# A change to a kernel

A Trainium2 kernel in raw Bass. Each change is traced through the code before it is run; then its result is given, and at the end why.

## The inputs

From the reference program:

~~~python
D_MODEL = 1024
BATCH = 1
SEQ = 512
DEPTH = 2
N_MIXERS = 2
HEAD_DIM_A = 64
DIL_GROUPS = ((128, 1), (512, 4), (2048, 16))
HEADS_PER_GROUP_A = 6
N_HEADS_A = HEADS_PER_GROUP_A * len(DIL_GROUPS)
WIDTH_A = N_HEADS_A * HEAD_DIM_A
N_BUCKETS = 32
T5_MAX_DISTANCE = 1024
N_HEADS_B = 16
QK_NOPE_DIM = 64
QK_ROPE_DIM = 32
V_HEAD_DIM = 64
Q_LORA_RANK = 256
KV_LORA_RANK = 128
WIDTH_B = N_HEADS_B * V_HEAD_DIM
IN_B = Q_LORA_RANK + KV_LORA_RANK + QK_ROPE_DIM + WIDTH_B
ROPE_THETA = 10000.0
Q_BLOCK = 128
DEPTH_A = (DEPTH + N_MIXERS - 1) // N_MIXERS
DEPTH_B = DEPTH // N_MIXERS
DEEPNORM_ALPHA = (2.0 * DEPTH) ** 0.25
DEEPNORM_BETA = (8.0 * DEPTH) ** -0.25
LN_EPS = 1e-5
RMS_EPS = 1e-6
NEG_INF = -1e30
N_META = 16
D_RNN = D_MODEL
LRU_HEADS = 16
LRU_HEAD_DIM = D_RNN // LRU_HEADS
CONV_A = 4
LRU_C = 8.0
D_CONV = D_MODEL
CONV_B = 3
N_GROUPS = 4
EXPERTS_PER_GROUP = 8
N_EXPERTS = N_GROUPS * EXPERTS_PER_GROUP
TOP_K = 2
D_EXPERT = D_MODEL // 2
BLK = 128
def setup_inputs(seed=0):
    out = dict(first_inputs(seed))
    for name, value in second_inputs(seed + 1).items():
        if name != "x":
            out[name + "_2"] = value
    return out
def setup_inputs(seed=0):
    import zlib
    import numpy as np
    out = dict(_drawn_inputs(seed))
    spreads = {}
    factors = {'c': 2.848,
     'rel_bias': 8.0,
     'ada_b': 8.0,
     'a_w_in': 4.845,
     'a_w_out': 6.33,
     'b_w_in': 2.958,
     'b_q_norm': 8.0,
     'b_w_uq': 8.0,
     'b_kv_norm': 8.0,
     'b_w_out': 2.967,
     'lru_conv_b_2': 3.353,
     'lru_b_a_2': 41.419,
     'lru_b_i_2': 21.352,
     'moe_b_group_2': 5.532,
     'moe_b_expert_2': 17.858}
    for name, (base, spread) in spreads.items():
        noise = np.random.default_rng([zlib.crc32(name.encode()), seed]).standard_normal(out[name].shape)
        drawn = base * np.exp(spread * noise) if base else spread * noise
        out[name] = __import__('jax').numpy.asarray(drawn.astype(out[name].dtype))
    for name, factor in factors.items():
        out[name] = (out[name] * factor).astype(out[name].dtype)
    return out
~~~

## The kernel

This version passes the check below. Parts that the changes do not touch are left out, as marked.

~~~python
# ... lines 1 to 3 stand in the diff
from concourse import mybir
F32 = mybir.dt.float32
BF16 = mybir.dt.bfloat16
I32 = mybir.dt.int32
U32 = mybir.dt.uint32
ALU = mybir.AluOpType
ACT = mybir.ActivationFunctionType
AX = mybir.AxisListType
P = 128
D = 1024
DC = D // P
S = 512
NT = S // P
META = 16
TM = META + S
GROUPS = 3
HPG = 6
HD = 64
WA = GROUPS * HPG * HD
GW = HPG * HD
# ... lines 24 to 33 left out
NE = 32
# ... lines 35 to 39 left out
HEAVY = 7
FIXED = 2
NBS = NE + HEAVY
NPR = (NBS + 1) // 2
NOVER = 16
NBLK = NBS + NOVER
EMPTY = 1 << 12
ALPHA = 4.0 ** 0.25
# ... lines 48 to 55 stand in the diff
    large = exact + (np.log(np.maximum(n, 1).astype(np.float32) / np.float32(exact)) / np.float32(np.log(1024 / exact))
                     * (half - exact)).astype(np.int32)
    return np.where(rel > 0, half, 0) + np.where(n < exact, n, np.minimum(large, half - 1))
def constants():
    d = 255 - np.arange(2 * 256)
    sel = np.zeros((NB + 1, GROUPS, 512), np.float32)
    for g, dil in enumerate(DILS):
# ... lines 63 to 69 left out
    heads = np.zeros((HPG, GC, P), np.float32)
# ... lines 71 to 74 left out
    ang = np.arange(S, dtype=np.float32)[:, None] * inv[None, :]
# ... lines 76 to 81 left out
def expert_stream(l):
    out = [("expert", l, (e, w)) for e in range(FIXED) for w in range(2)] + [("expert", l, (e, 2)) for e in range(FIXED)]
    for e in range(FIXED, NE):
        out += [("expert", l, (e, w)) for w in range(2)] + [("expert", l, (e - 1, 2))] * (e > FIXED)
    return out + [("expert", l, (NE - 1, 2))]
def plan_slabs():
    out = [("ada", 0, s) for s in FIRST_MODS]
    for g in range(GROUPS):
# ... lines 90 to 94 left out
    out += [("win_a", 0, (3, g)) for g in range(GROUPS)]
# ... lines 96 to 100 left out
    out += [("sc_in", 0, (t, h)) for h in range(2) for t in (1, 2, 0)] + [("sc_out", 0, s) for s in range(2)]
    out += expert_stream(1)
    return out
STREAM = plan_slabs()
# ... lines 105 to 115 stand in the diff
        prev.append(last.get(s))
        use.append(1 if prev[-1] is None else use[prev[-1]] + 1)
# ... lines 118 to 124 stand in the diff
               ("b_i", 8), ("lam", 8)):
    PROWS[_n] = _at
    _at += _k
NROWS = _at
# ... lines 129 to 134 left out
    return [NE - FIXED + s if s < FIXED else HEAVY_AT.index(s) if s in HEAVY_AT else next(light) for s in range(NE)]
RANK = expert_ranks()
def expert_blocks():
    return [(s, RANK[s] + min(RANK[s], HEAVY) + i) for s in range(NE) for i in range(1 + (RANK[s] < HEAVY))]
# ... lines 139 to 144 stand in the diff
    after = [[order[i - 1]] if i else [] for i in range(len(order))]
    if hold:
        after[1:4] = [], [order[0]], [order[1], order[2]]
    return after
# ... lines 149 to 180 left out
for _i, (_l, _s) in enumerate(LATE_MODS):
# ... lines 182 to 185 left out
for _g in range(2):
    FILL_A[33 + _g] += [f"negmax{_g}", f"den{_g}"]
JOBS = plan_jobs()
JOB = {n: i for i, n in enumerate(JOBS)}
assert len(JOB) == len(JOBS)
OUT = {n: i for i, n in enumerate(n for n in JOBS if n[:3] == "out")}
UNITS_A = [(0, 2 * c + i, n) for c in range(GC) for n in range(NT) for i in range(2)] + \
    [(g, h, None) for g in (1, 2) for h in range(HPG)]
# ... lines 194 to 199 left out
def build(nc, a, out):
    with ExitStack() as ctx:
        def sb(name, shape, dt=F32):
            return ctx.enter_context(nc.sbuf_tensor(name, shape, dt))
# ... lines 204 to 212 stand in the diff
        ones_h = sb("ones_h", [P, P], BF16)
        cols = sb("cols", [P, LN0 + LNROWS])
        csilu = sb("csilu", [P, 2, DC])
        fold1 = csilu
        mod = sb("mod", [P, 2, 24])
# ... lines 218 to 245 stand in the diff
        bias12 = [at(R0 + 11520 + 768 * g, HPG * P).rearrange("p (h j) -> p h j", j=P) for g in range(2)]
        scores_sb = [at(R0 + 13056 + 512 * i, 512) for i in range(3)]
        pt_a = [at(4608, 512), at(R0 + 14592, 512), lnp[:, 1, 0:512], lnp[:, 1, 512:D]]
        x_first = at(qkv_at[1], NT * D).rearrange("p (t d) -> p t d", d=D)
        q_g = [at(qkv_at[g % 2], GC * S).rearrange("p (c t) -> p c t", t=S) for g in range(GROUPS)]
        k_g = [at(qkv_at[g % 2] + 1536, GC * S).rearrange("p (c t) -> p c t", t=S) for g in range(GROUPS)]
        v_g = [at(qkv_at[g % 2] + 3072, NT * GW).rearrange("p (t f) -> p t f", f=GW) for g in range(GROUPS)]
        sg_a = at(qkv_at[1], 9 * S).rearrange("p (c t) -> p c t", t=S)
        rows_m = at(R0 + 9216, 3 * S).rearrange("p (g t) -> p g t", t=S)
        rows_d = at(R0 + 10752, 3 * S).rearrange("p (g t) -> p g t", t=S)
        rows_t = at(R0 + 12288, S)
        rows_s = at(R0 + 12800, S)
        vB = at(0, NT * D).rearrange("p (t f) -> p t f", f=D)
        sgB = at(R0, DC * S).rearrange("p (c t) -> p c t", t=S)
        qB = [at(R0 + 4096 + 512 * i, S) for i in range(4)]
        kB = [at(R0 + 8192 + 512 * i, S) for i in range(4)]
        q_swap = at(R0 + 10240, S)
        krB = at(R0 + 6144, S)
        latB = at(R0 + 6656, 3 * S).rearrange("p (c t) -> p c t", t=S)
        rot = at(R0 + 11264, 2 * S).rearrange("p (c t) -> p c t", t=S)
        tmp_b = [at(R0 + 12288, S), at(R0 + 12800, S)]
        pt_b = [at(4096, 512), at(R0 + 14592, 512), at(4608, 512), at(R0 + 10752, 512)]
        oT_b = HT[:, :, META:TM]
        yT = at(R0, DC * TM).rearrange("p (c t) -> p c t", t=TM)
        sT = at(R0 + 4224, 2 * TM).rearrange("p (c t) -> p c t", t=TM)
        gx = at(R0 + 5280, 2 * TM).rearrange("p (c t) -> p c t", t=TM)
        root = at(R0 + 6336, 2 * TM).rearrange("p (c t) -> p c t", t=TM)
        wa_bd = at(R0 + 7392, 4 * P).rearrange("p (t i f) -> p t i f", t=2, i=2)
        upad = at(R0 + 12672, TM + 3)
        tA = at(R0 + 13204, TM)
        tB = at(R0 + 13732, TM)
        xcs = [at(R0 + 8192 + TM * i, TM) for i in range(2)]
        NC_ = S + 2
# ... lines 279 to 295 stand in the diff
        tq = at(RT + 640, 5 * NE).rearrange("p (t n) -> p t n", n=NE)
        ohb = at(RT + 800, 80).bitcast(BF16).rearrange("p (t n) -> p t n", n=NE)
        g8 = at(RT + 880, 40).rearrange("p (t n) -> p t n", n=8)
        e8 = at(RT + 920, 40).rearrange("p (t n) -> p t n", n=8)
        gi8 = at(RT + 960, 40).bitcast(U32).rearrange("p (t n) -> p t n", n=8)
# ... lines 301 to 320 stand in the diff
        part_no = at(R0 + 15170, 1)
        ovf = at(RT + 1250, NOVER + 1)
        prow = at(R0, P)
        prow2 = at(R0 + 128, P)
        brow = at(R0 + 256, 1536).rearrange("p (g i) -> p g i", g=3)
        bsel = at(R0 + 1792, 1536).rearrange("p (g i) -> p g i", g=3)
# ... lines 327 to 333 stand in the diff
        bvec = dram("bias_vectors", [HPG, 3, 512])
        x1_d = dram("x1_rows", [S, D])
        h_d = [dram(f"h_rows{l}", [(TM, S)[l], D]) for l in range(2)]
        ya_d = [dram(f"assignment_rows{l}", [2 * (TM, S)[l], D]) for l in range(2)]
        ya_half = [y.rearrange("r (h d) -> (r h) d", h=2) for y in ya_d]
        slab_landed = [sem(f"slab_landed{i}") for i in range(SLABS)]
        proj_done = sem("proj_done")
        proj_free = [sem(f"proj_free{i}") for i in range(2)]
# ... lines 342 to 347 stand in the diff
        csilu_ready, mod_row, mod_sum = sem("csilu_ready"), sem("mod_row"), sem("mod_sum")
        diag_ready = sem("diag_ready")
        turned = sem("turned")
        turn_copied = [sem(f"turn_copied{h}") for h in range(2)]
# ... lines 352 to 355 left out
        factors_ready, yT_ready, silu_ready = sem("factors_ready"), sem("yT_ready"), sem("silu_ready")
# ... lines 357 to 363 left out
        route_ready = sem("route_ready")
        fac_in, fac_exp = sem("fac_in"), sem("fac_exp")
        s_ready, root_ready = sem("s_ready"), sem("root_ready")
        lam_a, lam_b = sem("lam_a"), sem("lam_b")
# ... lines 368 to 374 stand in the diff
        zg_ready, gate_done = sem("zg_ready"), sem("gate_done")
        yo_sent = [sem(f"yo_sent{i}") for i in range(2)]
        yin_in = [sem(f"yin_in{t}") for t in range(5)]
        alpha_done, scale_ready = sem("alpha_done"), sem("scale_ready")
        comb_done, squares_ready = sem("comb_done"), sem("squares_ready")
        ov = [{n: sem(f"over_{n}{l}") for n in ("w", "x", "xt", "xc", "g", "t", "z", "hs", "tg", "h", "y", "yo", "out")}
              for l in range(2)]
# ... lines 382 to 388 stand in the diff
            return slice(0, META) if tile == 4 else slice(META + P * tile, META + P * (tile + 1))
        def rows_of(tile):
            return META if tile == 4 else P
        LN_TILES = [(l, t) for l, ts in ((0, range(4)), (1, range(4)), (2, (4, 0, 1, 2, 3)), (3, (4, 0, 1, 2, 3)),
                                         (4, range(4)), (5, range(4))) for t in ts]
        LN = {k: i for i, k in enumerate(LN_TILES)}
# ... lines 395 to 398 left out
        COMBINED = {k: i for i, k in enumerate(k for k in LN_TILES if k[0] in (3, 5))}
        TURNED = {k: i for i, k in enumerate((k, t) for k in range(6) for t in (((4,) if 2 <= k <= 4 else ()) + (0, 1, 2, 3)))}
# ... lines 401 to 415 left out
        def pair_rows(j):
            return P if 2 * j + 1 < NBS else CAP
# ... lines 418 to 423 left out
        def backwards(ap):
            dims = [list(x) for x in ap.ap]
            step, n = dims[-1]
            return bass.AP(ap.tensor, ap.offset + step * (n - 1), dims[:-1] + [[-step, n]])
        def spread(ap, at_dim, n):
            dims = [list(x) for x in ap.ap]
# ... lines 430 to 443 left out
        def consumed(turn):
            kind, l, s = STREAM[turn]
            if kind == "expert":
                at_, w = s
                return (gate_done, gu_ready, y_ready)[w], NBS * l + BLOCKS_TO[at_]
            last = {
                "ada": lambda: f"mod{l}_{s}",
                "win_a": lambda: f"qkv{s[1]}_{(2, 5, 9)[s[0]]}" if s[0] < 3 else f"sgA_{3 * s[1] + 2}",
                "wout_a": lambda: "outA_3",
                "win_b": lambda: ("lat_3", "sgB_3", "sgB_7")[s],
                "ukv": lambda: "kn_15", "uq": lambda: "kn_15",
                "wout_b": lambda: "outB_3",
                "lru_in": lambda: f"{'ux' if s > 1 else 'uy'}_{3 + 4 * (s % 2)}",
                "lru_out": lambda: "outC_3",
                "sc_in": lambda: f"{('bg', 'cg', 'cv')[s[0]]}_{3 + 4 * s[1]}",
                "sc_out": lambda: "outD_3",
            }[kind]()
            return proj_done, JOB[last] + 1
        def source(kind, l, s):
# ... lines 463 to 472 left out
            if kind == "win_b":
                lo = (0, 416, 928)[s]
                return cols_(a["b_w_in"][0], lo, (416, 512, 512)[s])
            if kind == "ukv":
                return rows_(a["b_w_ukv"][0], 0, KVL)
            if kind == "uq":
                return rows_(a["b_w_uq"][0], 0, QL)
            if kind == "wout_b":
                return rows_(a["b_w_out"][0], 512 * s, 512)
            if kind == "lru_in":
                return cols_(a["lru_w_in_2"][0], 512 * s, 512)
            if kind == "lru_out":
                return rows_(a["lru_w_out_2"][0], 512 * s, 512)
            if kind == "sc_in":
                return cols_(a["sc_w_in_2"][0], D * s[0] + 512 * s[1], 512)
# ... lines 488 to 496 left out
        def expert_slab(turn, w):
            return shaped(turn, DC, FE) if w < 2 else shaped(turn, 2, 2 * D)
        def landed(eng, turn):
            eng.wait_ge(slab_landed[SLOT[turn]], 16 * USE[turn])
        @block.sync
        def _(sp):
            def dense(turn):
                if PREV[turn] is not None:
                    sp.wait_ge(*consumed(PREV[turn]))
                src = source(*STREAM[turn])
                sp.dma_start(shaped(turn, src.shape[1], src.shape[2]), src).then_inc(slab_landed[SLOT[turn]], 16)
            def experts(l):
                chosen, first = {}, TURN[("expert", l, (0, 0))]
                for _, _, (at_, w) in expert_stream(l):
                    turn = TURN[("expert", l, (at_, w))]
                    if (at_, w) == (FIXED, 0):
                        sp.wait_ge(order_ready, l + 1)
                    if at_ < FIXED:
                        chosen[at_] = at_
                    elif w == 0:
                        chosen[at_] = sp.value_load(order_i[RANK[at_]:RANK[at_] + 1, 0:1], min_val=0, max_val=NE - 1)
# ... lines 518 to 526 stand in the diff
                        dense(turn)
                o, base = ov[l], first + RING - 1
                sp.wait_ge(y_ready, NBS * (l + 1))
                sp.wait_ge(route_ready, l + 1)
                n_over = sp.value_load(over_i[0:1, NOVER:NOVER + 1], min_val=0, max_val=NOVER)
                with sp.If(n_over > 0):
                    for j in range(NOVER):
                        with sp.If(n_over > j):
                            if j:
                                sp.wait_ge(o["y"], j)
                            e = sp.value_load(over_i[0:1, j:j + 1], min_val=0, max_val=NE - 1)
                            for w in range(3):
                                sp.dma_start(expert_slab(base + w, w), expert_source(l, e, w)).then_inc(o["w"], 16)
                            sp.wait_ge(o["y"], j + 1)
                        with sp.Else():
                            sp.nop()
                with sp.Else():
                    sp.nop()
            load_params(sp, PARAMS[:5])
            e0, e1 = TURN[("expert", 0, (0, 0))], TURN[("expert", 1, (0, 0))]
            for turn in range(2):
                dense(turn)
            sp.dma_start(x_first, a["x"][0].rearrange("(t p) d -> p t d", p=P)).then_inc(x_in, 16)
# ... lines 550 to 552 left out
            for t in range(5):
                sp.wait_ge(yin_in[t], 16)
# ... lines 555 to 558 left out
        def _(pe):
            count = [0]
            def begin(name, ahead=0):
                n = count[0] + ahead
                assert JOBS[n] == name, (JOBS[n], name)
# ... lines 564 to 569 left out
            def product(dst, pairs):
                for i, (w, m) in enumerate(pairs):
# ... lines 572 to 929 left out
            pe.wait_ge(yT_ready, DC - 1)
# ... lines 931 to 933 left out
            pe.wait_ge(yT_ready, DC)
            out_and_turn(3, (4, 0, 1, 2, 3), lambda t, middle: token_major(f"outC_{t}", t, lambda k: yT[:, k, tokens(t)], parts_c, middle),
                         router(0), hold=True)
            def route(l):
# ... lines 938 to 945 left out
                end(product(b0[:, 0:NE], [(ones_h[0:NE, :], above[0:NE, :])]))
# ... lines 947 to 949 left out
                pe.matmul(b0[:, 0:NBLK], ones[0:1, :], empty_row, start=True, stop=False)
                for i in range(n):
                    r = rows_of(i // 2)
                    pe.wait_ge(hot_ready, (0, 10)[l] + i + 1)
                    ins = pe.matmul(b0[:, 0:NBLK], row_hot[0:r, i, :], block_hot[0:r, i, :], start=False, stop=i == n - 1)
                end(ins)
            def turn_rows(rows, n):
                for c in range(DC):
                    o = P * (c % 4)
                    ins = pe.transpose(ps[:, c // 4, o:o + n], rows[0:n, c:D:DC], ident[0:n, 0:n])
                return ins
# ... lines 961 to 970 left out
            def down(w, hidden, bank_):
                for k in range(FC):
                    for i in range(2):
                        o = D * (k % 2) + 512 * i
                        ins = pe.matmul(ps[CAP * i:CAP * (i + 1), bank_, :], hidden[:, k // 2, k % 2, :], w[:, k // 2, o:o + 512],
                                        start=k == 0, stop=k == FC - 1)
# ... lines 977 to 986 stand in the diff
                J = NPR * l + n // 2
                rows_t = xeT[J % 2][:, :, CAP * (n % 2):CAP * (n % 2 + 1)]
                pe.wait_ge(xet_copied, J + 1)
# ... lines 990 to 997 left out
            def block_turn(l, n):
                B = NBS * l + n
# ... lines 1000 to 1002 left out
                turn_hidden(hs[B % 2], 4 + B % 2).then_inc(tg_ready, 1)
            def block_out(l, n):
                B = NBS * l + n
                td = TURN[("expert", l, (BLOCKS[n][0], 2))]
# ... lines 1007 to 1010 left out
                down(expert_slab(td, 2), hb[B % 2], 6 + B % 2).then_inc(y_ready, 1)
            def over_blocks(l):
                o, base = ov[l], TURN[("expert", l, (0, 0))] + RING - 1
                pe.wait_ge(route_ready, l + 1)
                n_over = pe.value_load(over_i[0:1, NOVER:NOVER + 1], min_val=0, max_val=NOVER)
                with pe.If(n_over > 0):
                    for j in range(NOVER):
                        with pe.If(n_over > j):
                            pe.wait_ge(o["x"], 16 * (j + 1))
                            turn_rows(xe[0], CAP).then_inc(o["xt"], 1)
                            pe.wait_ge(o["xc"], DC * (j + 1))
                            pe.wait_ge(o["w"], 48 * (j + 1))
                            wide(expert_slab(base, 0), 0, xeT[0][:, :, 0:CAP], 2)
                            wide(expert_slab(base + 1, 1), 1, xeT[0][:, :, 0:CAP], 2).then_inc(o["g"], 1)
                            pe.wait_ge(o["hs"], j + 1)
                            turn_hidden(hs[0], 4).then_inc(o["tg"], 1)
                            pe.wait_ge(o["h"], j + 1)
                            down(expert_slab(base + 2, 2), hb[0], 6).then_inc(o["y"], 1)
                            pe.wait_ge(o["yo"], j + 1)
# ... lines 1030 to 1033 left out
            def experts(l):
# ... lines 1035 to 1047 left out
                pe.wait_ge(yo_ready, NBS * (l + 1))
# ... lines 1049 to 1051 left out
            HALVES = ((META - 2, META - 2 + 257), (META - 2 + 257, TM))
            first = [(f"{n}_0", t, shaped(t, DC, 512), slice(0, P), HALVES)
# ... lines 1054 to 1103 left out
        def _(act):
# ... lines 1105 to 1153 left out
            def sums(t):
                n = LN[(5, t)]
                x, o = X[:, t, :], 32 * (n % 2)
                act.wait_ge(comb_done, COMBINED[(5, t)] + 1)
# ... lines 1158 to 1164 left out
                act.activation(squared, x, ACT.Square, bias=spec[:, o + 1:o + 2], accum_out=spec[:, o + 2:o + 3]).then_inc(squares_ready, 1)
# ... lines 1166 to 1221 left out
            for u in range(NUA + 1):
                if u < NUA:
                    g, h, n = UNITS_A[u]
                    act.wait_ge(max_ready, u + 1)
                    sp = scores_sb[u % 3]
                    if g == 0:
                        w = P * (min(NT, n + 2) - max(0, n - 1))
                        act.activation(sp[:, 0:w], sp[:, 0:w], ACT.Exp, bias=negm[:, 0, n, h:h + 1],
                                       accum_out=den[:, 0, n, h:h + 1]).then_inc(probs_ready, 1)
# ... lines 1231 to 1248 left out
            act.activation(at(R0 + 9216, 3 * S)[0:HPG, :], at(R0 + 9216, 3 * S)[0:HPG, :], ACT.Exp).then_inc(fac_exp, 1)
# ... lines 1250 to 1290 left out
            def lru_decay(c):
                if c >= 2:
                    act.wait_ge(yT_ready, c - 1)
# ... lines 1294 to 1318 left out
            def xet_copy(l, j):
                J, n = NPR * l + j, pair_rows(j)
                act.wait_ge(xt_done, J + 1)
                if J >= 2:
                    act.wait_ge(gu_ready, NBS * l + max(0, 2 * j - 2))
# ... lines 1324 to 1330 left out
            def gate_tanh(B):
# ... lines 1332 to 1334 left out
                act.activation(zg[B % 2], ps[:, 2 + B % 2, 0:256], ACT.Tanh, scale=0.5).then_inc(tanh_ready, 1)
            def yo_copy(B):
# ... lines 1337 to 1339 left out
                act.activation(yo[B % 2], ps[:, 6 + B % 2, :], ACT.Copy).then_inc(yo_ready, 1)
            def experts(l):
# ... lines 1342 to 1355 left out
                with act.If(n_over > 0):
                    for j in range(NOVER):
                        with act.If(n_over > j):
                            act.wait_ge(o["xt"], j + 1)
                            for c in range(DC):
                                act.activation(xeT[0][:, c, 0:CAP], turned_pair(CAP)[:, c, :], ACT.Identity,
                                               scale=row_cols[:, l, 0, c:c + 1], bias=row_cols[:, l, 1, c:c + 1]).then_inc(o["xc"], 1)
                            act.wait_ge(o["g"], j + 1)
                            act.activation(zg[0], ps[:, 2, 0:256], ACT.Tanh, scale=0.5).then_inc(o["t"], 1)
# ... lines 1365 to 1369 left out
                            act.activation(yo[0], ps[:, 6, :], ACT.Copy).then_inc(o["yo"], 1)
# ... lines 1371 to 1395 left out
        def _(vec):
# ... lines 1397 to 1558 left out
            def scores_max_a(u):
# ... lines 1560 to 1565 left out
                b, sp = ps[:, 4 + u % 2, :], scores_sb[u % 3]
                if g == 0:
# ... lines 1568 to 1573 left out
                    vec.tensor_reduce(negm[:, 0, n, h:h + 1], sp[:, 0:w], AX.X, ALU.max, negate=True).then_inc(max_ready, 1)
                else:
# ... lines 1576 to 1578 left out
                    vec.tensor_reduce(negm[:, g, :, h], tiles4(sp), AX.X, ALU.max, negate=True).then_inc(max_ready, 1)
# ... lines 1580 to 1779 left out
            def lru_scan(c):
# ... lines 1781 to 1787 left out
                vec.scalar_tensor_tensor(yT[:, c, :], sT[:, c % 2, :], 0.25, yT[:, c, :], ALU.mult, ALU.mult).then_inc(yT_ready, 1)
# ... lines 1789 to 1810 left out
            def route(l):
# ... lines 1812 to 1830 left out
                vec.tensor_scalar(above[0:NE], key[0:NE], cnt[0:NE, 1, 0:1], None, ALU.is_lt).then_inc(above_ready, 1)
# ... lines 1832 to 1862 left out
                step(vec.tensor_copy(place, place_i))
                for i in range(2 * nt):
                    mark(vec.tensor_scalar(row_hot[:, i, :], column_no, place[:, i:i + 1], None, ALU.is_equal))
                    vec.tensor_scalar(block_hot[:, i, :], block_no, place[:, 10 + i:11 + i], assign_no[:, i:i + 1],
                                      ALU.is_equal, ALU.mult).then_inc(hot_ready, 1)
                vec.wait_ge(pg_exp, l + 1)
                step(vec.tensor_reduce(sm[:, 6, 0:nt], adr[:, 0:nt, 0:NG], AX.X, ALU.add))
                step(vec.scalar_tensor_tensor(sm[:, 7, 0:nt], sm[:, 5, 0:nt], 1.0, sm[:, 6, 0:nt], ALU.add, ALU.mult))
                step(vec.reciprocal(gates[:, 0, 0:nt], sm[:, 7, 0:nt]))
                mark(vec.tensor_tensor(gates[:, 1, 0:nt], gates[:, 0, 0:nt], sm[:, 5, 0:nt], ALU.mult))
                name = f"table{l}"
                done(vec, name)
                step(vec.tensor_copy(slot_tok, job_bank(name, NBLK)))
                lo, hi = slice(0, CAP), slice(CAP, P)
                vec.tensor_scalar(pair_tok[lo], slot_tok[lo, 0:NBS:2], 1, None, ALU.arith_shift_right).then_inc(tok_ready, 1)
                vec.tensor_scalar(pair_tok[hi, 0:NBS // 2], slot_tok[hi, 1:NBS:2], 1, None, ALU.arith_shift_right).then_inc(tok_ready, 1)
                free(vec.tensor_copy(emptied, job_bank(name, NBLK)), name)
                taken(vec, name)
                vec.tensor_scalar(half_id, emptied, 2.0, upper[:, 0:1], ALU.mult, ALU.add).then_inc(tok_ready, 1)
                vec.tensor_scalar(slot_tok[lo, NBS:NBLK], slot_tok[lo, NBS:NBLK], 1, None, ALU.arith_shift_right).then_inc(tok_ready, 1)
                step(vec.tensor_tensor(ovt, spread(cnt[0:1, 2, :], 1, NOVER), spread(expert_of[0:1, 0:NOVER], 2, NE), ALU.is_le))
                mark(vec.tensor_copy(ovf[0:1, NOVER:NOVER + 1], cnt[0:1, 2, NE - 1:NE]))
                step(vec.tensor_reduce(ovf[0:1, 0:NOVER], ovt, AX.X, ALU.add))
                step(vec.tensor_scalar(ovf[0:1, 0:NOVER], ovf[0:1, 0:NOVER], float(NE - 1), None, ALU.min))
# ... lines 1887 to 1889 left out
            def hidden(B):
                vec.wait_ge(tanh_ready, B + 1)
                z, b = zg[B % 2], 2 + B % 2
# ... lines 1893 to 1896 left out
                vec.scalar_tensor_tensor(hs[B % 2], z, 0.5, ps[:, b, 256:512], ALU.mult, ALU.mult).then_inc(hs_ready, 1)
            def hidden_copy(B):
# ... lines 1899 to 1901 left out
                vec.tensor_copy(hb[B % 2], turned_hidden(4 + B % 2)).then_inc(hb_ready, 1)
            def experts(l):
                vec.wait_ge(row_cols_in, 64)
                first_rows(l)
# ... lines 1906 to 1913 stand in the diff
                with vec.If(n_over > 0):
                    for j in range(NOVER):
                        with vec.If(n_over > j):
                            vec.wait_ge(o["t"], j + 1)
                            vec.scalar_tensor_tensor(zg[0], zg[0], 1.0, ps[:, 2, 0:256], ALU.add, ALU.mult).then_inc(o["z"], 1)
                            vec.wait_ge(o["z"], j + 1)
                            vec.scalar_tensor_tensor(hs[0], zg[0], 0.5, ps[:, 2, 256:512], ALU.mult, ALU.mult).then_inc(o["hs"], 1)
                            vec.wait_ge(o["tg"], j + 1)
                            vec.tensor_copy(hb[0], turned_hidden(4)).then_inc(o["h"], 1)
# ... lines 1923 to 1926 left out
            def alpha(l, t):
                r, x = rows_of(t), X[0:rows_of(t), t, :]
                vec.wait_ge(h_out, 16 * (5 if l == 0 else 9))
                vec.wait_ge(lnp_in, 32 * (3 + 2 * l))
                step(vec.scalar_tensor_tensor(x, x, ALPHA, lnp[0:r, 0, :], ALU.mult, ALU.mult))
                vec.scalar_tensor_tensor(x, lnp[0:r, 1, :], ALPHA, x, ALU.mult, ALU.add).then_inc(alpha_done, 1)
            def first_rows(l):
                vec.wait_ge(xt_done, NPR * l + 1)
                for c in range(DC // 2, DC):
                    ins = vec.tensor_scalar(xeT[NPR * l % 2][:, c, :], turned_pair(P)[:, c, :], row_cols[:, l, 0, c:c + 1],
                                            row_cols[:, l, 1, c:c + 1], ALU.mult, ALU.add)
# ... lines 1938 to 1940 left out
            def combine(l, t, between=None):
                n = COMBINED[(3 + 2 * l, t)]
                r = rows_of(t)
                x, y = X[0:r, t, :], yin[t][0:r]
                vec.wait_ge(alpha_done, 5 if l == 0 else 9)
                vec.wait_ge(yin_in[t], 16 * (l + 1))
                mark(vec.scalar_tensor_tensor(x, y[:, 0, :], gates[0:r, 0, t:t + 1], x, ALU.mult, ALU.add))
# ... lines 1948 to 1950 left out
                vec.scalar_tensor_tensor(x, y[:, 1, :], gates[0:r, 1, t:t + 1], x, ALU.mult, ALU.add).then_inc(comb_done, 1)
                vec.wait_ge(comb_done, n + 1)
# ... lines 1953 to 1957 left out
            def summed(t):
                o = 32 * (LN[(5, t)] % 2)
                vec.wait_ge(squares_ready, t + 1)
                vec.tensor_scalar(spec[:, o + 14:o + 15], spec[:, o + 2:o + 3], 1.0 / D, LN_EPS, ALU.mult, ALU.add).then_inc(var_ready, 1)
# ... lines 1962 to 2001 left out
        def _(pool):
# ... lines 2003 to 2034 left out
            pool.dma_start(bvec, brow[0:HPG, :, :]).then_inc(bvec_out, 16)
            pool.wait_ge(bvec_out, 16)
            pool.dma_start(bias0, bass.AP(bvec.tensor, 0, [[1, P], [1536, HPG], [1, 384]])).then_inc(toep_in, 16)
            for g in (1, 2):
                pool.dma_start(bias12[g - 1], bass.AP(bvec.tensor, 512 * g + P, [[1, P], [1536, HPG], [1, P]])).then_inc(toep_in, 16)
            LNP = [(a["ln_g"][0], a["ln_b"][0]), (a["ln_g"][1], a["ln_b"][1])] + [
                (a["ln_g_2"][l, i], a["ln_b_2"][l, i]) for l in range(2) for i in range(2)]
            def load_lnp(l):
                for i in range(2):
                    v = LNP[l][i]
                    pool.dma_start(lnp[:, i, :], bass.AP(v.tensor, v.offset, [[0, P], [1, D]])).then_inc(lnp_in, 16)
# ... lines 2046 to 2058 left out
            pool.dma_start(X[:, 0:NT, :], a["x"][0].rearrange("(t p) d -> p t d", p=P)).then_inc(x_back, 16)
            pool.wait_ge(factors_ready, 1)
            pool.wait_ge(lnp_in, 32)
            for t in range(NT):
                affine(0, t)
                pool.dma_start(x1_d[P * t:P * (t + 1), :], X[:, t, :]).then_inc(x1_out, 16)
# ... lines 2065 to 2076 left out
            pool.dma_start(X[:, 0:NT, :], x1_d.rearrange("(t p) d -> p t d", p=P)).then_inc(x1_back, 16)
            pool.dma_start(meta_x[0:META, :], a["meta_tokens_2"]).then_inc(meta_in, 16)
# ... lines 2079 to 2092 left out
            load_lnp(2)
            for c in range(2, DC):
                load_bd(c)
            pool.wait_ge(yT_ready, DC)
# ... lines 2097 to 2100 left out
            for at_, pattern, first in ((block_no[:, 0:FIXED], [[1, FIXED]], NBS - FIXED),
                                        (fives[:, :, 0:2], [[2, HEAVY], [1, 2]], 0),
                                        (fives[:, :, 2:5], [[3, HEAVY], [1, 3]], 2 * HEAVY),
                                        (block_no[:, FIXED + 5 * HEAVY:NBS], [[1, lights - 3 * HEAVY]], 5 * HEAVY),
                                        (block_no[:, NBS:NBLK], [[1, NOVER]], NBS)):
                pool.iota(at_, pattern=pattern, base=first, channel_multiplier=0, allow_small_or_imprecise_dtypes=True)\
# ... lines 2107 to 2112 left out
            for l in range(2):
                for i, v in enumerate((a["ln_g_2"][l, 0], a["ln_b_2"][l, 0])):
                    pool.dma_start(row_cols[:, l, i, :], v.rearrange("(p c) -> p c", c=DC)).then_inc(row_cols_in, 16)
                pool.dma_start(rw[:, l, :, 0:NG], a["moe_w_group_2"][l].rearrange("(c p) n -> p c n", p=P)).then_inc(rw_in, 16)
                pool.dma_start(rw[:, l, :, NG:36], a["moe_w_expert_2"][l].rearrange("(c p) n -> p c n", p=P)).then_inc(rw_in, 16)
                vg, ve = a["moe_b_group_2"][l], a["moe_b_expert_2"][l]
                pool.dma_start(rb[:, l, 0:NG], bass.AP(vg.tensor, vg.offset, [[0, P], [1, NG]])).then_inc(rw_in, 16)
                pool.dma_start(rb[:, l, NG:36], bass.AP(ve.tensor, ve.offset, [[0, P], [1, NE]])).then_inc(rw_in, 16)
            def rows_out(l, t):
                r0 = P * t
                pool.wait_ge(normed, 2 * LN[(2 + 2 * l, t)] + 2)
                pool.dma_start(h_d[l][r0:r0 + rows_of(t), :], X[0:rows_of(t), t, :]).then_inc(h_out, 16)
            def gather_rows(l, rows, to):
                return pool.indirect_dma_start(out=to, out_offset=None, in_=h_d[l],
                                               in_offset=bass.IndirectOffsetOnAxis(ap=rows, axis=0),
                                               bounds_check=(TM if l == 0 else S) - 1, oob_is_err=False)
            def scatter_rows(l, column, of):
                return pool.indirect_dma_start(out=ya_half[l],
                                               out_offset=bass.IndirectOffsetOnAxis(ap=half_id[:, column:column + 1], axis=0),
# ... lines 2132 to 2140 stand in the diff
                scatter_rows(l, n, yo[B % 2]).then_inc(yo_sent[B % 2], 16)
# ... lines 2142 to 2159 stand in the diff
                pool.wait_ge(route_ready, l + 1)
                n_over = pool.value_load(over_i[0:1, NOVER:NOVER + 1], min_val=0, max_val=NOVER)
                with pool.If(n_over > 0):
                    for j in range(NOVER):
                        with pool.If(n_over > j):
                            gather_rows(l, slot_tok[0:CAP, NBS + j:NBS + j + 1], xe[0][0:CAP]).then_inc(o["x"], 16)
                            pool.wait_ge(o["yo"], j + 1)
                            scatter_rows(l, NBS + j, yo[0]).then_inc(o["out"], 16)
# ... lines 2168 to 2170 left out
                with pool.Else():
                    pool.nop()
            def combined(l, order):
                for t in order:
# ... lines 2175 to 2180 stand in the diff
                        affine(3, t)
                    else:
                        for h in range(2):
                            pool.wait_ge(ln_done, LN_DONE[(5, 0)] + 2 * t + h)
                            pool.dma_start(out[0, P * t:P * (t + 1), 512 * h:512 * h + 512], X[:, t, 512 * h:512 * h + 512])\
# ... lines 2186 to 2190 left out
            load_lnp(4)
# ... lines 2192 to 2201 left out
def kernel(**inputs):
    import numpy as _np
    import concourse.bacc as _bacc
    from concourse import mybir as _mybir
    from concourse.bass_utils import run_bass_kernel_spmd as _run
# ... lines 2207 to 2210 left out
    for name, value in given.items():
        v = _np.ascontiguousarray(value)
        arrays[f"in_{name}_dram"] = v
        aps[name] = nc.dram_tensor(f"in_{name}_dram", v.shape, _mybir.dt.from_np(v.dtype), kind="ExternalInput").ap()
    out = nc.dram_tensor("out_0_dram", (1, S, D), F32, kind="ExternalOutput").ap()
# ... lines 2216 to 2218 left out
~~~

## The check

Each version is built for the chip and then run in the instruction-level simulator with its race detector on. The run must end, and the outputs must be finite and agree with the reference within bounds. A version can fail by a data race, a semaphore race, a deadlock, NaN or inf, wrong values, a read of memory that it has not written, or a refusal by the build. The simulator fills memory that was never written with NaN and refuses most reads of bytes that still belong to an earlier tile.

## Change 1, to the kernel above

~~~diff
--- before.py
+++ after.py
@@ -1,3 +1,4 @@
+from collections import deque
 from contextlib import ExitStack
 import numpy as np
 import concourse.bass as bass
@@ -48,8 +49,10 @@
 LN_EPS = 1e-5
 RMS_EPS = 1e-6
 RING = 6
-SLABS = 8
+SLABS = 9
 SLAB = 4096
+LENT = 8
+LAST_LENT = 24
 def bucket(rel):
     half, exact = NB // 2, NB // 4
     n = np.abs(rel)
@@ -105,11 +108,14 @@
 TURN = {k: n for n, k in enumerate(STREAM)}
 def place_slabs():
     slot, use, prev, last, ring_at = [], [], [], {}, 0
-    for n, (kind, l, _) in enumerate(STREAM):
+    for n, (kind, l, at_) in enumerate(STREAM):
         if kind == "expert":
-            i = n - TURN[("expert", l, (0, 0))]
-            cycle = [(ring_at + j) % RING for j in range(RING)] + list(range(RING, SLABS))
-            s = cycle[i % SLABS]
+            if n == TURN[("expert", l, (0, 0))]:
+                cycle = deque([(ring_at + j) % RING for j in range(RING)] + list(range(RING, SLABS)))
+            if cycle[0] == LENT and l == 0 and at_[0] > LAST_LENT:
+                cycle.popleft()
+            s = cycle[0]
+            cycle.rotate(-1)
         else:
             s, ring_at = ring_at, (ring_at + 1) % RING
         slot.append(s)
@@ -118,7 +124,6 @@
         last[s] = n
     return slot, use, prev
 SLOT, USE, PREV = place_slabs()
-assert 3 * NE % SLABS == 0
 PROWS = {}
 _at = 0
 for _n, _k in (("c", 8), ("ada_b", 48), ("qn", 2), ("kvn", 1), ("conv_w", 32), ("conv_b", 8), ("b_a", 8),
@@ -139,6 +144,7 @@
 BLOCKS = expert_blocks()
 assert [c for _, c in BLOCKS] == [NBS - FIXED + i for i in range(FIXED)] + [c for g in range(HEAVY) for c in (
     2 * g, 2 * g + 1, *range(2 * HEAVY + 3 * g, 2 * HEAVY + 3 * g + 3))] + list(range(5 * HEAVY, NBS - FIXED))
+LENT_BACK = sum(s <= LAST_LENT for s, _ in BLOCKS)
 BLOCKS_TO = [sum(s <= t for s, _ in BLOCKS) for t in range(NE)]
 assert len(BLOCKS) == NBS and sorted(c for _, c in BLOCKS) == list(range(NBS))
 def routers_after(order, hold):
@@ -204,9 +210,9 @@
         def sem(name):
             return ctx.enter_context(nc.semaphore(name))
         ring = sb("ring", [P, RING * SLAB])
-        arena = sb("arena", [P, 24576])
+        arena = sb("arena", [P, 25600])
         lnp = sb("lnp", [P, 2, D])
-        gate_b = sb("gate_b", [P, D])
+        gate_b = arena[:, 5120:6144]
         ident = sb("ident", [P, P])
         ones = sb("ones", [P, P])
         before = sb("before", [P, P], BF16)
@@ -218,28 +224,29 @@
         lamc = sb("lamc", [P, 4, DC])
         half_b = sb("half_b", [P, 2, DC])
         spec = sb("spec", [P, 64])
-        expert_of = arena[:, 24528:24560]
+        expert_of = arena[:, 25552:25584]
         group_of = sb("group_of", [P, NE])
         negm = sb("negm", [P, GROUPS, NT, HPG])
-        den = arena[:, 24448:24448 + GROUPS * NT * HPG].rearrange("p (g t h) -> p g t h", g=GROUPS, t=NT)
+        den = arena[:, 25472:25472 + GROUPS * NT * HPG].rearrange("p (g t h) -> p g t h", g=GROUPS, t=NT)
         nmax = sb("nmax", [P, 8])
         dsum = sb("dsum", [P, 8])
-        slot_tok = arena[:, 23760:23760 + NBLK].bitcast(I32)
-        half_id = arena[:, 23824:23824 + NBLK].bitcast(I32)
-        pair_tok = arena[:, 23880:23880 + NPR].bitcast(I32)
-        row_cols = arena[:, 23900:23900 + 4 * DC].rearrange("p (l i c) -> p l i c", l=2, i=2)
+        slot_tok = arena[:, 24784:24784 + NBLK].bitcast(I32)
+        half_id = arena[:, 24848:24848 + NBLK].bitcast(I32)
+        pair_tok = arena[:, 24904:24904 + NPR].bitcast(I32)
+        row_cols = arena[:, 24924:24924 + 4 * DC].rearrange("p (l i c) -> p l i c", l=2, i=2)
         key_bias = sb("key_bias", [P, NE])
         upper = sb("upper", [P, 1])
         empty_row = negm[0:1].rearrange("p g t h -> p (g t h)")[:, 0:NBLK]
         order_i = mod[0:NE].rearrange("p l n -> p (l n)")[:, 0:1].bitcast(I32)
         over_i = sb("over_i", [1, NOVER + 1], I32)
-        gates = arena[:, 24560:24570].rearrange("p (k t) -> p k t", k=2)
+        gates = arena[:, 25584:25594].rearrange("p (k t) -> p k t", k=2)
         ps = ctx.enter_context(nc.psum_tensor("ps", [P, 8, 512], F32))
         def at(o, n):
             return arena[:, o:o + n]
         X = at(0, 5 * D).rearrange("p (t d) -> p t d", d=D)
-        HT = at(5120, DC * TM).rearrange("p (c t) -> p c t", t=TM)
-        R0 = 9344
+        HT = at(6144, DC * TM).rearrange("p (c t) -> p c t", t=TM)
+        R0 = 10368
+        M0 = R0 + 1920
         qkv_at = [0, R0 + 4608]
         oT_a = at(R0, 9 * S).rearrange("p (c t) -> p c t", t=S)
         bias0 = at(R0 + 9216, HPG * 384).rearrange("p (h j) -> p h j", j=384)
@@ -279,17 +286,17 @@
         zT = at(R0, DC * S).rearrange("p (c t) -> p c t", t=S)
         zpad = [at(R0 + 4224 + 528 * i, NC_) for i in range(2)]
         cgs = [at(R0 + 5280 + 528 * i, NC_) for i in range(2)]
-        xe = [at(R0 + D * i, D) for i in range(3)]
-        xeT = [at(R0 + 4096 + 1024 * i, 1024).rearrange("p (c t) -> p c t", t=P) for i in range(2)]
-        zg = [at(R0 + 3072 + 256 * i, 256) for i in range(2)]
-        hs = [at(R0 + 3584 + 256 * i, 256) for i in range(2)]
-        hb = [at(R0 + 6144 + 256 * i, 256).rearrange("p (c h t) -> p h c t", c=2, h=2) for i in range(2)]
-        yo = [at(R0 + 7168 + 512 * i, 512) for i in range(2)]
+        xe = [at(M0 + D * i, D) for i in range(2)]
+        xeT = [at(M0 + 2048 + 1024 * i, 1024).rearrange("p (c t) -> p c t", t=P) for i in range(2)]
+        zg = [at(M0 + 4096 + 256 * i, 256) for i in range(2)]
+        hs = [at(M0 + 4608 + 256 * i, 256) for i in range(2)]
+        hb = [at(M0 + 5120 + 256 * i, 256).rearrange("p (c h t) -> p h c t", c=2, h=2) for i in range(2)]
+        yo = [at(M0 + 5632 + 512 * i, 512) for i in range(2)]
         yin = [at(R0 + 2 * D * i, 2 * D).rearrange("p (k d) -> p k d", k=2) for i in range(5)]
-        rw = at(R0 + 12288, 2 * DC * 36).rearrange("p (l c n) -> p l c n", l=2, c=DC)
-        rb = at(R0 + 12864, 72).rearrange("p (l n) -> p l n", l=2)
-        lg = at(R0 + 12936, 5 * 40).rearrange("p (t n) -> p t n", n=40)
-        RT = R0 + 13136
+        rw = at(R0 + 12672, 2 * DC * 36).rearrange("p (l c n) -> p l c n", l=2, c=DC)
+        rb = at(R0 + 13248, 72).rearrange("p (l n) -> p l n", l=2)
+        lg = at(R0 + 13320, 5 * 40).rearrange("p (t n) -> p t n", n=40)
+        RT = M0 + 4224
         elm = at(RT, 5 * NE).rearrange("p (t n) -> p t n", n=NE)
         oh = at(RT + 160, 10 * NE).rearrange("p (k t n) -> p k t n", k=2, n=NE)
         adr = at(RT + 480, 5 * NE).rearrange("p (t n) -> p t n", n=NE)
@@ -301,20 +308,20 @@
         ei8 = at(RT + 1000, 40).bitcast(U32).rearrange("p (t n) -> p t n", n=8)
         sm = at(RT + 1040, 80).rearrange("p (n t) -> p n t", t=5)
         cnt = at(RT + 1120, 4 * NE).rearrange("p (n e) -> p n e", e=NE)
-        key, key_col, heavy, base_of, need, over_at = (at(23936 + NE * i, NE) for i in range(6))
-        need_i = at(23936 + NE * 6, NE).bitcast(I32)
-        full = at(24160, NE)
-        above = at(24160 + NE, NE // 2).bitcast(BF16)
-        slot_i = at(24160 + 2 * NE, 10).bitcast(I32)
-        place_i = at(24160 + 3 * NE, 20).bitcast(I32)
-        rank = at(24160 + 4 * NE, NE)
-        slot_of = at(R0 + 20, 10).rearrange("p (t k) -> p t k", k=2)
-        place = at(R0, 10 * 2)
-        picked = at(R0 + 32, 2 * 5 * NE).rearrange("p (k t n) -> p k t n", k=2, n=NE)
-        emptied = at(R0 + 7168, NBLK)
-        row_hot = at(R0 + 576, 10 * P).rearrange("p (i r) -> p i r", r=P)
-        block_hot = at(R0 + 1856, 10 * NBLK).rearrange("p (i b) -> p i b", b=NBLK)
-        ovt = at(R0 + 6656, NOVER * NE)[0:1].rearrange("p (j e) -> p j e", e=NE)
+        key, key_col, heavy, base_of, need, over_at = (at(24960 + NE * i, NE) for i in range(6))
+        need_i = at(24960 + NE * 6, NE).bitcast(I32)
+        full = at(25184, NE)
+        above = at(25184 + NE, NE // 2).bitcast(BF16)
+        slot_i = at(25184 + 2 * NE, 10).bitcast(I32)
+        place_i = at(25184 + 3 * NE, 20).bitcast(I32)
+        rank = at(25184 + 4 * NE, NE)
+        slot_of = at(M0 + 20, 10).rearrange("p (t k) -> p t k", k=2)
+        place = at(M0, 10 * 2)
+        picked = at(M0 + 32, 2 * 5 * NE).rearrange("p (k t n) -> p k t n", k=2, n=NE)
+        emptied = at(M0 + 6400, NBLK)
+        row_hot = at(M0 + 576, 10 * P).rearrange("p (i r) -> p i r", r=P)
+        block_hot = at(M0 + 1856, 10 * NBLK).rearrange("p (i b) -> p i b", b=NBLK)
+        ovt = at(M0 + 5632, NOVER * NE)[0:1].rearrange("p (j e) -> p j e", e=NE)
         column_no = at(R0 + 14976, P)
         block_no = at(R0 + 15104, NBLK)
         assign_no = at(R0 + 15160, 10)
@@ -327,7 +334,7 @@
         relb = at(R0 + 3328, 18)
         hsel = lnp[0:HPG, 0, 0:GC * P].rearrange("p (c f) -> p c f", f=P)
         meta_x = X[:, 4, :]
-        squared = at(5120, D)
+        squared = at(6144, D)
         mod_rows = [at(512 * i, 512) for i in range(4)]
         def dram(name, shape, dt=F32):
             return nc.dram_tensor(name, shape, dt, kind="Internal").ap()
@@ -342,6 +349,7 @@
         prow_set, prow_in = sem("prow_set"), sem("prow_in")
         consts_in, numbers_set, hot_ready = sem("consts_in"), sem("numbers_set"), sem("hot_ready")
         rot_in = sem("rot_in")
+        meta_back = sem("meta_back")
         x_in, meta_in, x_back, x1_out, x1_back = (sem(n) for n in ("x_in", "meta_in", "x_back", "x1_out", "x1_back"))
         pool_own, pool_set = sem("pool_own"), sem("pool_set")
         vec_own, act_own = sem("vec_own"), sem("act_own")
@@ -368,7 +376,7 @@
         rw_in, h_out = sem("rw_in"), sem("h_out")
         pg_in, pg_exp, onehot_ready, tok_ready = (sem(n) for n in ("pg_in", "pg_exp", "onehot_ready", "tok_ready"))
         order_ready, above_ready = sem("order_ready"), sem("above_ready")
-        xe_landed = [sem(f"xe_landed{i}") for i in range(3)]
+        xe_landed = [sem(f"xe_landed{i}") for i in range(2)]
         xt_done, xet_copied, xet_half = sem("xt_done"), sem("xet_copied"), sem("xet_half")
         gu_ready, tanh_ready, hs_ready, tg_ready, hb_ready, y_ready, yo_ready = (
             sem(n) for n in ("gu_ready", "tanh_ready", "hs_ready", "tg_ready", "hb_ready", "y_ready", "yo_ready"))
@@ -382,7 +390,7 @@
         out_sent = sem("out_sent")
         def slab(turn):
             s = SLOT[turn]
-            return ring[:, s * SLAB:(s + 1) * SLAB] if s < RING else at((5120, R0 + 8192)[s - RING], SLAB)
+            return ring[:, s * SLAB:(s + 1) * SLAB] if s < RING else at((R0 + 8576, 8192, 4096)[s - RING], SLAB)
         def bank(name):
             return 2 * (JOB[name] % 2)
         def tokens(tile):
@@ -518,9 +526,12 @@
                     if PREV[turn] is not None:
                         sp.wait_ge(*consumed(PREV[turn]))
                     if turn == first + RING:
+                        sp.wait_ge(*((yT_ready, DC) if l == 0 else (comb_done, COMBINED[(3, 3)] + 1)))
+                    if turn == first + RING + 1:
                         done(sp, f"router{l}_3")
-                    if turn == first + RING + 1:
-                        sp.wait_ge(*((yT_ready, DC) if l == 0 else (comb_done, COMBINED[(3, 3)] + 1)))
+                    if turn == first + RING + 2:
+                        sp.wait_ge(h_out, 16 * (5 if l == 0 else 9))
+                        sp.wait_ge(xe_landed[NPR * l % 2], 16 * (NPR * l // 2 + 1))
                     sp.dma_start(expert_slab(turn, w), expert_source(l, chosen[at_], w)).then_inc(slab_landed[SLOT[turn]], 16)
                 if l == 0:
                     for turn in range(first + 3 * NE, first + 3 * NE + 2):
@@ -977,10 +988,10 @@
                 return ins
             def turn_pair(l, j):
                 J = NPR * l + j
-                pe.wait_ge(xe_landed[J % 3], 16 * (J // 3 + 1))
+                pe.wait_ge(xe_landed[J % 2], 16 * (J // 2 + 1))
                 if J:
                     pe.wait_ge(xet_copied, J)
-                turn_rows(xe[J % 3], pair_rows(j)).then_inc(xt_done, 1)
+                turn_rows(xe[J % 2], pair_rows(j)).then_inc(xt_done, 1)
             def block_in(l, n):
                 B = NBS * l + n
                 tg, tu = (TURN[("expert", l, (BLOCKS[n][0], w))] for w in range(2))
@@ -1906,8 +1917,11 @@
                 for n in range(NBS):
                     hidden(NBS * l + n)
                     hidden_copy(NBS * l + n)
-                    if 1 <= n < (6 if l == 0 else 5):
+                    if 1 <= n < 5:
                         alpha(l, n - 1)
+                    if l == 0 and n == LENT_BACK + 3:
+                        vec.wait_ge(meta_back, 16)
+                        alpha(0, 4)
                 o = ov[l]
                 n_over = vec.value_load(over_i[0:1, NOVER:NOVER + 1], min_val=0, max_val=NOVER)
                 vec.wait_ge(y_ready, NBS * (l + 1))
@@ -2132,9 +2146,9 @@
                                                in_=of, in_offset=None, bounds_check=4 * (TM if l == 0 else S) - 1, oob_is_err=False)
             def gather(l, j):
                 J, n = NPR * l + j, pair_rows(j)
-                if J >= 3:
-                    pool.wait_ge(xt_done, J - 2)
-                gather_rows(l, pair_tok[0:n, j:j + 1], xe[J % 3][0:n]).then_inc(xe_landed[J % 3], 16)
+                if J >= 2:
+                    pool.wait_ge(xt_done, J - 1)
+                gather_rows(l, pair_tok[0:n, j:j + 1], xe[J % 2][0:n]).then_inc(xe_landed[J % 2], 16)
             def scatter(l, n):
                 B = NBS * l + n
                 pool.wait_ge(yo_ready, B + 1)
@@ -2142,18 +2156,21 @@
             def experts(l):
                 pool.wait_ge(tok_ready, 4 * l + 2)
                 pool.wait_ge(h_out, 16 * (5 if l == 0 else 9))
-                for j in range(3):
+                for j in range(2):
                     gather(l, j)
                 pool.wait_ge(tok_ready, 4 * l + 4)
+                gather(l, 2)
                 gather(l, 3)
-                gather(l, 4)
                 for n in range(NBS):
                     scatter(l, n)
-                    if n % 2 and (n + 9) // 2 < NPR:
-                        gather(l, (n + 9) // 2)
-                    if n == 10:
-                        pool.wait_ge(alpha_done, 5 if l == 0 else 9)
-                        load_lnp(3 + 2 * l)
+                    if n % 2 and (n + 7) // 2 < NPR:
+                        gather(l, (n + 7) // 2)
+                    if l == 0 and n == LENT_BACK:
+                        pool.wait_ge(*consumed(max(t for t in range(len(STREAM)) if SLOT[t] == LENT and STREAM[t][1] == 0)))
+                        pool.dma_start(X[0:META, 4, :], h_d[0][S:TM, :]).then_inc(meta_back, 16)
+                    if l == 1 and n == NBS - 2:
+                        pool.wait_ge(alpha_done, 9)
+                        load_lnp(5)
                 for par in range(2):
                     pool.wait_ge(yo_sent[par], SENT(l, par))
                 o = ov[l]
@@ -2175,6 +2192,9 @@
                     r = rows_of(t)
                     pool.dma_start(yin[t][0:r], ya_d[l][2 * P * t:2 * P * t + 2 * r, :].rearrange("(p k) d -> p k d", k=2))\
                         .then_inc(yin_in[t], 16)
+                if l == 0:
+                    pool.wait_ge(alpha_done, 5)
+                    load_lnp(3)
                 pool.wait_ge(lnp_in, 32 * (4 + 2 * l))
                 for t in order:
                     if l == 0:
~~~

### Trace

1. The diff, in order.
- Import of deque. SLABS 8 to 9; LENT = 8, LAST_LENT = 24.
- `place_slabs` walks a rotating cycle and drops slot 8 for layer 0 when `at_[0] > LAST_LENT`; the divisibility assert goes.
- `LENT_BACK` counts blocks with s <= 24.
- The arena grows by 1024 columns, `gate_b` moves to arena 5120:6144, HT to 6144, R0 to 10368, M0 = R0+1920 = 12288.
- Expert buffers move to M0, `xe` drops from 3 to 2; router scratch moves; constants move by 1024.
- `meta_back` is new; extra slab addresses become (R0+8576, 8192, 4096).
- sync waits for turns first+6, +7, +8; PE and Pool use J % 2; alpha(0,4) is late; load_lnp moves.

2. Space. Arena plus 4 KiB, `gate_b` tensor minus 4 KiB: net 0 bytes per partition. The semaphore count changes by +1 (`slab_landed8`), +1 (`meta_back`), -1 (`xe_landed2`): net +1. The total before cannot be formed from the printed lines.

3. Address map. X is 0..5120, tile 4 at 4096..5120; `gate_b` 5120..6144; HT 6144..10368 (8*528 = 4224); R0 = 10368. Slot 6 is R0+8576 = 18944..23040; slot 7 is 8192..12288; slot 8 is 4096..8192. M0 buffers: xe 12288..14336, xeT 14336..16384, zg 16384..16896, hs 16896..17408, hb 17408..17920, yo 17920..18944. Slot 6 starts at exactly 18944, so the pieces abut without overlap. rw begins at R0+12672 = 23040, the end of slot 6. rw 576 columns to 23616, rb 72 to 23688, lg 200 to 23888. slot_tok starts at 24784; tA at R0+13204 = 23572 belongs to the earlier lru phase, as do upad and tB. column_no at R0+14976 = 25344..25472, then block_no 25472, assign_no 25528, part_no 25538.

4. Router scratch. RT = M0+4224 = 16512; cnt ends at RT+1248 = 17760; ovf RT+1250..1267 = 17779. This crosses zg (16384), hs and hb. Old RT sat at R0+13136, clear of zg. Does zg's first write race with routing? Routing finishes ovf and table work on Vector before `hidden(0)`; zg is written by ACT after gu_ready, which needs gathered rows, hence tok_ready from the later Vector steps. The ovf steps come after tok_ready 3 of 4, and over_i's write lies in left-out lines 1887 to 1889. `gu_ready` for block 0 needs `xet_copied`, whose half is Vector's `first_rows`, run in `experts` after `route` on Vector: `xet_half` counts it. Vector issue order plus the `step` waits put ovf before first_rows. ACT's zg write at block 0 follows. RT also begins at 16512, past xeT's end 16384, so ACT's xeT copy meets none of it. Closed.

5. ovt at M0+5632 = 17920..18432 is yo[0]; emptied at M0+6400 = 18688..18743 lies in yo[1]. emptied is read by the half_id step, counted in tok_ready. yo is written after y_ready of block 0, after the Vector route. Closed. row_hot at M0+576 = 12864..14144 and block_hot M0+1856 = 14144..14694 lie in xe and xeT. Gathers write xe after tok_ready 2, after `done(vec, table)`; the table matmuls read row_hot before that. For xe[1] to 14336 overlaps block_hot, also read by that matmul. picked at M0+32..352, place M0..20 and slot_of lie in xe[0], read before the table. Closed. xeT written by ACT needs xt_done, after the gathers. Closed.

6. yin = R0 + 2048*i: 10368..20608. It overlaps slots 6 and 7 and the M0 buffers. Layer 0's combine reads yin after experts; slot 6 of layer 1 waits comb_done for (3,3), last in the order (4,0,1,2,3). Slot 7 of layer 1 (8192..12288) crosses HT and yin[0] (10368..12416). It waits on router1_3 and, being queued on sync after first+RING, on comb_done. Before the change slot 6 was HT only. Closed. In layer 0, slot 7 covers R0..12288, yT and HT: yT is R0..14592, read by outC. Router0_3 done follows outC_3 in the job order on PE. Slot 6 at 18944..23040 in layer 0: wa_bd at R0+7392 = 17760..18272, xcs R0+8192 = 18560..19616, upad R0+12672. Those are consumed by the lru, ended by yT_ready DC. wa_bd is outside. rw at 23040 is loaded after yT_ready DC. Closed.

7. Slot 8 at 4096..8192 holds X tile 4, gate_b and HT[6144..8192]. Sync waits router0_3 (already), h_out 80, and xe_landed[0]≥16. h_out 80 means all five h rows were written out of X, tile 4 included. Does gate_b hold anything live? Its users are left out: the name suggests the attention gate broadcast in the first layers. `squared` at 6144 is ACT's scratch for (5,t), in HT then; gate_b at 5120 previously overlapped nothing. pt_a 4608..5120 and vB 0..4096 with pt_b to 5120 do not reach 5120. mod_rows reach 2048. So gate_b is disjoint from X, HT, and the old HT start 5120 is moved too. fold1 is csilu. Closed on printed lines.

8. The extra wait `xe_landed[NPR*l % 2] >= 16*(NPR*l//2+1)`. NBS = 39, NPR = 20. l=0: xe_landed[0] ≥ 16. l=1: J=20, xe_landed[0] ≥ 176 = the eleventh use. J=0,2,..18 are ten, J=20 eleventh. Layer 1 can hold the count at 16*11; later gathers J=22 raise it more, monotone. Are two in flight on one semaphore? Gather J waits xt_done ≥ J-1, meaning pair J-2 turned, after its landing wait. One per slot. Closed.

9. Could the sync queue deadlock? The first slabs of turn first+8 wait for the first gather, which needs tok_ready and h_out. Stream: experts 0 and 1 give turns 0..3 w0,w1, turns 4,5 down; turns 6,7 expert 2. At (FIXED,0), turn 6, sync waits `order_ready`, from routing. Turn 8 is expert 1's... for e=2 no down is added (e > FIXED false), so turn 8 is expert 3 w0. Block order by `BLOCKS` needs experts 0, 1, 2 first. Closed.

10. Gather order on Pool. Initial 0,1; then 2 waits xt_done 1, 3 waits xt_done 2. Scatter loop: n=1 gathers (1+7)/2 = 4, needing xt_done 3; n=3 gathers 5; n=31 gathers 19; n=33 gives 20, excluded. All of 0..19 appear once. At n=1 Pool has waited yo_ready 2; pair 2 turning needs xe 2 landed and xet_copied 2. `xet_copy` for J=2 waits gu_ready ≥ 2, from blocks already passed. PE's turn position is partly hidden in 1035..1047. If PE turns pair j+1 or j+2 ahead of blocks: pair j+2 for block pair j needs gather j+2. Gather 4 follows scatter 1, gather n=2k+1 brings k+4. Turning pair k+3 in front of block_out(2k+1) needs gather k+3, which follows scatter 2k-1. That holds with slack; and gather k+4 needs turn of pair k+2. Before, gather k+5 needed turn of k+2 likewise. No cycle appears.

11. Placement. Layer 0: cycle has 9 slots; slot 8 popped when it heads the cycle with at_ > 24. Since at_ for a down turn is e-1, `at_[0] > 24` first holds at expert 25's w0 (e=25). Turn indices: expert e≥3 has turns 3e-1, 3e, 3e+1 = w0, w1, down of e-1 (6,7 for e=2; 8,9,10 for e=3). Slot 8 takes i ≡ 8 mod 9: 8, 17, ..., 71, 80. i=71: 3e-1 with e=24, w0 of expert 24: allowed. i=80: 3*27-1, e=27: popped. So the last lent turn is expert 24 gate (w=0), consumed at gate_done, NBS*0+BLOCKS_TO[24].

12. `LENT_BACK` = BLOCKS_TO[24], assuming BLOCKS sorted by s. Pool at n == LENT_BACK waits `gate_done` ≥ LENT_BACK, then loads h_d[0][512:528] into X[0:16,4]. The wait is on a count already passed, since yo_ready n+1 was awaited. HEAVY_AT is left out; LENT_BACK is 25 plus the heavy ones up to 24, at most 32. LENT_BACK+3 ≤ 35 < 39. Good. h_d row layout: `rows_out` uses r0 = 128*t, tile 4 at 512, 16 rows: matches.

13. Vector at n = LENT_BACK+3 waits meta_back; Pool's DMA follows scatter(LENT_BACK), needing yo_ready LENT_BACK+1 and gather. PE, ACT need Pool gathers and, through `yo_sent`, earlier scatters; Vector's hidden_copy(n) already done. Pool reaches the DMA without needing Vector beyond block LENT_BACK and gather's xt_done, which needs xet_copied, ACT's. No cycle. X tile 4 was normalized before h_out? alpha takes X after the normed write, and h_d holds the same values, fp32 both. Exact. But affine(2,t): does h_d contain pre-affine normed rows? `rows_out` waits normed, and expert rows apply row_cols ln_g_2, ln_b_2; alpha applies lnp. X tile 4 reload is pre-affine, the form alpha scales. Match.

14. alpha counts: layer 0: tiles 0..3 at n=1..4 and tile 4: 5 total. Layer 1: n 1..4, total 9. Alpha(0,4) reads lnp (ln 2), and load_lnp(3) moves after alpha_done 5 in `combined`. Does lnp(3) count match? lnp_in ≥ 32*4 afterwards; alpha waits 96. Layer 1: load_lnp(4) precedes, load_lnp(5) at n = 37. Matches.

15. Layer 1 in slot 8: no popping (`l == 0`), slot 8 covers X tile 4 (unused: layer 1 has tiles 0..3), gate_b, HT 6144..8192. `squared` at 6144..7168 is written by ACT in sums for (5,t), after comb_done of layer 1, after experts. Slot 8's reads precede: all blocks. Overflow slabs: base = first+RING-1, base..base+2 = turns first+5, +6, +7, slots ring, 6 and 7; 96 turns later these are idle. Prefetch at the end of layer 0: turns first+96, +97 dense are sc_in; do they need slots used by overflow? Ring slots for sc_in start at ring_at; overflow uses cycle[5], previously the same. The sc_in start is ring_at..., cycle[0], cycle[1]; distinct.

16. PREV across layers: layer 1's first use of slot 7 has PREV from layer 0, consumed long before. Layer 1 X tile 4 read by affine(3,4): combine at layer 0 tile 4 precedes comb_done(3,3), but the affine by Pool follows. Slot 8 in layer 1 waits h_out 144, routing of layer 1: PE job order puts those behind. HT's tile 4 reading by the sc conv is closed by router1_3. Closed.

17. Slot 8 in layer 0 against HT readers: routers read HT and router0_3 is last of order (4,0,1,2,3). Overlap 8192 of slots 7 and 8: disjoint. Layer 0 yin at R0+2048*4 = 18560..20608 for tile 4 lands on slot 6 and yo[1]; the yin DMA follows yo_sent waits and, for slot 6, y_ready of all blocks through yo_ready. Overflow turns use slots 6, 7; Pool's waits on o["out"] precede, in part left out.

18. Forecast. The riskiest access is the slot 8 slab landing on X tile 4 with its later reload; it is closed by `h_out`, the `gate_done` wait, and `meta_back`. gate_b's users lie in left-out lines, but its new place is disjoint from every printed early-phase view. A residual doubt is M0 scratch against left-out router lines. A pass is expected.

Verdict before the run: it passes the check (chance of passing: 77 in 100).

### Result

The version passed the check.

## Why change 1 passed

A near version failed with a data race:

~~~text
RaceCondition: Single-core race (core 0)
WRITE(arena) without proper synchronization with prior op WRITE(arena) that updates slab_landed7 to 16, but this WRITE only waited on slab_landed7 >= 0. The prior op is SDMA packets on HWDGE queue of SP (qSPDynamicHW) engines 0,1,2,3,4,5,6,7,8,9,10,11,12,13,14,15 (#53 on engine 0).
[cut]
~~~

From that version to this one:

~~~diff
--- before.py
+++ after.py
@@ -317,5 +317,5 @@
         rank = at(25184 + 4 * NE, NE)
         slot_of = at(M0 + 20, 10).rearrange("p (t k) -> p t k", k=2)
-        place = at(R0, 10 * 2)
+        place = at(M0, 10 * 2)
         picked = at(M0 + 32, 2 * 5 * NE).rearrange("p (k t n) -> p k t n", k=2, n=NE)
         emptied = at(M0 + 6400, NBLK)
~~~

The easiest place to break is the routing scratch. Slot 7 moves to arena 8192..12288, across R0 = 10368. Its layer-0 load is released by `order_ready`, which SP awaits at expert `FIXED`, and by `done(sp, f"router{l}_3")`, and no printed line after that makes Vector's `route` wait for the slab. So every buffer that `route` still uses after `order_ready` must lie clear of slot 7.

`M0 = R0 + 1920` is 12288, exactly slot 7's end. `place = at(M0, 10 * 2)` therefore covers 12288..12308. The rest of the M0 scratch runs on to `emptied`, which ends at 18743, below slot 6's start at 18944. Among what it overlaps instead are `xe`, `xeT`, `zg`, `hs`, `hb` and `yo`. `xe` is first written after `tok_ready`, behind the table made from `row_hot` and `block_hot`, whose building read `place`.

The near version differs only in `place = at(R0, 10 * 2)`, which is 10368..10388, inside slot 7. Its message names an arena write that does not wait for the SP DMA behind `slab_landed7`. The later writer is not named; it is likely Vector's `step(vec.tensor_copy(place, place_i))`. The deciding rule comes from the code's addresses and waits and from the message: a write by one engine and a DMA write on another engine's queue to the same bytes need a wait between them.

On a chip. No chip run of this version is shown, and a pass in the simulator leaves that open.

The trace in hindsight. The forecast was right. Step 3's address map decided it, with slot 7 at 8192..12288 and "xe 12288..14336", and step 5 placed `place` at M0..20. Step 5 tests the scratch against `xe`, `xeT` and `yo` only; it never asks whether `route` writes while slot 7 is landing, so the real risk is closed by numbers more than by argument. One detail is false: step 4 puts the `ovf` steps after `tok_ready` 3 of 4, but all four increments of `tok_ready` are printed ahead of them; its conclusion rests on Vector's order and stands. Steps 4 (`xet_half`), 7 (users of `gate_b`), 10 (where PE turns pairs) and 15 (what follows `expert_stream(0)`) rested partly on left-out lines. The pass settles, for the check, step 18's doubt about M0 scratch and step 2's unformed semaphore total.

To carry over. When a streamed buffer is moved over scratch, compare the range of every scratch view, small ones included, with the new range, and check that something orders its writes with the DMA.
